# A change to a kernel

A Trainium2 kernel in raw Bass. Each change is traced through the code before it is run; then its result is given, and at the end why.

## The inputs

From the reference program:

~~~python
D_MODEL = 1024
BATCH = 1
SEQ = 1024
DEPTH = 2
DEC_BATCH = 8
DEC_SEQ = 4
PAST_LEN = 8192
PAGE_SIZE = 128
N_MIXERS = 2
BRANCH = D_MODEL
HEAD_DIM = 128
N_HEADS = BRANCH // HEAD_DIM
HEAD_DK = HEAD_DIM
HEAD_DV = HEAD_DIM
CONV_W = 3
HGRN_CHUNK = 64
N_CONV_LAYERS = (DEPTH + 1) // 2
N_HGRN_LAYERS = DEPTH // 2
RMS_EPS = 1e-6
LOG_F_FLOOR = -20.0
kernel_name = "hybrid_shortconv_hgrn2_decode_step"
_drawn_inputs = setup_inputs
def setup_inputs(seed: int = 0) -> dict:
    key = jax.random.key(seed)
    ks = jax.random.split(key, 11)
    E = BRANCH
    return {
        "x_prompt": jax.random.normal(ks[0], (BATCH, SEQ, D_MODEL), jnp.float32),
        "x_sample": jax.random.normal(ks[1], (DEC_BATCH, DEC_SEQ, D_MODEL), jnp.float32),
        "state_conv": jax.random.normal(ks[2], (N_CONV_LAYERS, DEC_BATCH, CONV_W - 1, E), jnp.float32),
        "state_hgrn": 0.5 * jax.random.normal(ks[3], (N_HGRN_LAYERS, DEC_BATCH, N_HEADS, HEAD_DK, HEAD_DV), jnp.float32),
        "norm_pre": 1.0 + 0.05 * jax.random.normal(ks[4], (DEPTH, D_MODEL), jnp.float32),
        "w_in": jax.random.normal(ks[5], (DEPTH, D_MODEL, 4 * E), jnp.float32) * D_MODEL ** -0.5,
        "conv_w": jax.random.normal(ks[6], (N_CONV_LAYERS, CONV_W, E), jnp.float32) * CONV_W ** -0.5,
        "hgrn_lb_logits": 0.5 * jax.random.normal(ks[7], (N_HGRN_LAYERS, E), jnp.float32),
        "hgrn_onorm": 1.0 + 0.05 * jax.random.normal(ks[8], (N_HGRN_LAYERS, HEAD_DV), jnp.float32),
        "w_out": jax.random.normal(ks[9], (DEPTH, E, D_MODEL), jnp.float32) * E ** -0.5,
        "norm_post": 1.0 + 0.05 * jax.random.normal(ks[10], (DEPTH, D_MODEL), jnp.float32),
    }
def setup_inputs(seed=0):
    import zlib
    import numpy as np
    out = dict(_drawn_inputs(seed))
    spreads = {}
    factors = {}
    for name, (base, spread) in spreads.items():
        noise = np.random.default_rng([zlib.crc32(name.encode()), seed]).standard_normal(out[name].shape)
        drawn = base * np.exp(spread * noise) if base else spread * noise
        out[name] = __import__('jax').numpy.asarray(drawn.astype(out[name].dtype))
    for name, factor in factors.items():
        out[name] = (out[name] * factor).astype(out[name].dtype)
    return out
~~~

## The kernel

This version passes the check below. Parts that the changes do not touch are left out, as marked.

~~~python
from contextlib import ExitStack
import concourse.bass as bass
from concourse import mybir
F32 = mybir.dt.float32
F32R = mybir.dt.float32r
U8 = mybir.dt.uint8
ALU = mybir.AluOpType
ACT = mybir.ActivationFunctionType
AX = mybir.AxisListType
P = 128
D = 1024
KT = D // P
NP = 1024
NB, NS = 8, 4
NSAMP = NB * NS
T = NP + NSAMP
CH = T // 3
NCH = 3
# ... lines 19 to 21 left out
QSCALE = float(P) ** -0.5
# ... lines 23 to 27 left out
HT, QT = T // 2, T // 4
NQ = 4
KH = KT // 2
PRODUCTS = ("m1", "m2", "m6", "m7", "m5", "m4", "m3")
ORDER2 = (4, 0, 5, 1, 6, 2, 8, 3, 7)
PARTS = 4
class Events:
    def __init__(self, sem, names):
        self.sem, self.names = sem, list(names)
        self.index = {n: k for k, n in enumerate(self.names)}
        self.cursor = 0
    def now(self, name):
        assert self.names[self.cursor % len(self.names)] == name, (name, self.names[self.cursor % len(self.names)])
        self.cursor += 1
        return self.sem
    def at(self, round_, name):
        return round_ * len(self.names) + self.index[name] + 1
def build(nc, x_prompt, x_sample, state_conv, state_hgrn, norm_pre, w_in, conv_w, lb_logits, onorm,
          w_out, norm_post, y_prompt, y_sample, conv_p, conv_s, hgrn_p, hgrn_s):
    ctx = ExitStack()
    with ctx:
        def sb(name, shape, dt=F32):
            return ctx.enter_context(nc.sbuf_tensor(name, shape, dt))
        def sem(name):
            return ctx.enter_context(nc.semaphore(name))
        REG = 2 * KT * T
        SLOT = 2 * KH * HT
# ... lines 55 to 59 left out
        arena = sb("arena", [P, ARENA])
# ... lines 61 to 69 left out
        B_OP = {"m1": operand(reg_a, 0), "m2": operand(reg_a, 1), "m6": operand(reg_a, 2), "m7": operand(reg_a, 3),
                "m5": operand(reg_b, 0), "m4": operand(reg_b, 1), "m3": operand(reg_b, 2)}
        o_raw = nc.alloc_sbuf_tensor_at("o_raw", [P, KT * T], F32, offset=reg_b_at + 4 * 3 * SLOT)
        h_raw = o_raw[:, :].rearrange("p (k t) -> p k t", k=KT)
# ... lines 74 to 107 left out
        c_acc = pl.take(T)
        c_m1 = pl.take(HT)
        c_gate = pl.take(T)
# ... lines 111 to 132 left out
        r_K = pl.take(T)
        r_Q, r_f, r_q, r_kr, r_vr, r_g = [pl.take(T) for _ in range(6)]
# ... lines 135 to 137 left out
        r_tt = sb("r_tt", [P, T // 2])
# ... lines 139 to 148 left out
        r_sq = r_Q
# ... lines 150 to 153 left out
        o_t = rows_at(5 * D + 224 + T)
        o_g = rows_at(8 * T + 64)
        o_tr = [rows_at(8 * T + 64 + (1 + i) * D) for i in range(2)]
        assert 8 * T + 64 + 3 * D <= ARENA
        def o_part(i, half):
            rows = (wraw[:, 0].rearrange("p k c -> p (k c)"), wraw[:, 1].rearrange("p k c -> p (k c)"), r_q, r_vr)[i]
            return rows[:, half * HALF:(half + 1) * HALF]
        bank = [ctx.enter_context(nc.psum_tensor(f"bank{i}", [P, 512], F32)) for i in range(8)]
        x1_dram = nc.dram_tensor("x1_scratch", (T, D), F32, kind="Internal").ap()
# ... lines 163 to 167 left out
        bank_free = [sem(f"bank_free{i}") for i in range(4)]
        pool_ev = Events(sem("pool_ev"), ["id0", "id"] + [f"m{m}{s}" for m in MASKED for s in "abc"]
                         + [f"b{g}{s}" for g in range(3) for s in "abc"] + ["d0", "d1", "d2", "qb0"])
        S_AN = Events(sem("start_act_norm"), ["sq", "sd"])
        S_AT = Events(sem("start_act_split"), ["hi"])
        S_DN = Events(sem("start_dve_norm"), ["rs", "xn"])
        S_DT = Events(sem("start_dve_split"), ["ta", "tb"])
        S_LO = Events(sem("start_dve_lo"), ["lo"])
        T_DVE = Events(sem("sums_dve"), ["t1", "t3", "l5", "l7", "t2", "t4", "l6", "l4"])
        T_ACT = Events(sem("sums_act"), ["h5", "h7", "h6", "h4"])
# ... lines 178 to 184 stand in the diff
        M_PE = Events(sem("block_product"), [f"{m}{q}" for m in PRODUCTS for q in range(2)])
        C_ACT = Events(sem("conv_act"), [f"{s}{side}{q}" for side in "ab" for s in ("m1", "u2", "m7") for q in range(2)]
                       + ["g1", "g0"])
# ... lines 188 to 194 stand in the diff
        A_PO = Events(sem("out_act"), ["s0", "s1", "sd1", "sq", "sd2"])
        V_PO = Events(sem("out_dve"), ["ms", "rs", "t0", "t1", "x1", "rs2", "xn"])
        P_TR = Events(sem("turn_pe"), ["ta", "tb"])
        V_TR = Events(sem("turn_dve"), ["ga", "gb", "lo"])
        A_TR = Events(sem("turn_act"), ["hi"])
# ... lines 200 to 206 stand in the diff
                                     "vl", "vs", "am", "as", "w2", "u2", "qb", "k3c", "kl", "w4", "c4", "u4", "w8", "c8", "u8", "w16", "c16", "u16", "w32", "c32", "u32", "ss",
                                     "sn0", "snew", "w64", "c64", "u64"]
                    + [f"s{c}" for c in range(CK)] + ["r0", "r1", "rs", "rss", "on0", "on1", "ons"])
        AR = Events(sem("rec_act"), ["vh", "vt", "kts", "os", "sqs", "kt", "sq0", "sq1", "sd", "sds"])
# ... lines 211 to 218 left out
        NW2, NW3 = NW1 + KT, NW1 + 5 * KT
        LOADED = 2 * (KT - 1)
        G_IN2 = 4 * NQ
        G_OUT2 = G_IN2 + 4 * KT * NCH
        LASTP = 2 * (KT - 1) - 1
        J0_BANK = (0, 1, 2, 7)
        X_BANKS = ((6, 7), (0, 1))
        Y_BANKS, Z_BANKS = (2, 3), (4, 5)
        def wsrc(w, col):
            return w[:, bass.ds(col, P)].rearrange("(k p) c -> p k c", p=P)
        def emptied(n):
            return n + 1
        def bank_use(n):
            return n - KT
# ... lines 233 to 239 left out
        def _(sp):
            def load_w(n, src, slot, half, guard=True):
                if guard:
                    sp.wait_ge(w_lo, n - 1)
                sp.dma_start(wraw[:, slot], src).then_inc(w_in_s[slot], 16)
            def load_input(i):
                r = rows_of(i)
                src = x_prompt[0, i * P:(i + 1) * P, :] if i < 8 else x_sample.rearrange("b s d -> (b s) d")
                sp.dma_start(st_x[i % 3][0:r, :], src).then_inc(x_in[i % 3], 16)
            load_input(0)
            for src, row, n in ((norm_pre, PRE, 2), (norm_post, POST, 2), (conv_w[0], CW, 3), (lb_logits, LBL, 1)):
                sp.dma_start(st_vec[row:row + n * KT, :], src.rearrange("l (k p) -> (l k) p", p=P)).then_inc(vec_in, 16)
# ... lines 252 to 264 left out
            def load_pair(n, side, first=False):
                p = 2 * n + side
                for slot, t in ((0, 1 + 2 * side), (1, 2 * side)):
                    src = wsrc(w_in[0], n * P + (P + COL0[t]))
# ... lines 269 to 272 left out
                    sp.dma_start(wraw[:, slot], src).then_inc(w_in_s[slot], 16)
# ... lines 274 to 313 left out
            load_w(NW3 - 1, wsrc(w_in[1], ZC + (KT - 1) * P), 1, None)
            for k in range(KT):
                load_w(NW3 + k, wrows(w_out[1], k), k % 2, None)
# ... lines 317 to 340 left out
        def _(pool):
# ... lines 342 to 356 left out
            for g in range(3):
                own = bmask[g * NSAMP:(g + 1) * NSAMP, :]
                pool.memset(own, 1.0).then_inc(pool_ev.now(f"b{g}a"), 1)
# ... lines 360 to 385 left out
        def _(pe):
# ... lines 387 to 390 left out
            for k in range(KT):
                mm = nc.tensor.transpose(bank[6][:, k * 16:(k + 1) * 16], st_row[0:16, k * P:(k + 1) * P],
                                         ident[0:16, 0:16])
                if k < NQ:
                    mm.then_inc(bank_free[k], 1)
# ... lines 396 to 409 left out
            def group(b, w, src, c, use, mid=None):
                pe.wait_ge(bank_free[b], emptied(use))
# ... lines 412 to 421 left out
            def first_group(g):
                t, q = (g % 2, g // 2) if g < 2 * NQ else (g // NQ, g % NQ)
                b = J0_BANK[g % 4]
                pe.wait_ge(bank_free[g % 4], emptied(g // 4))
# ... lines 426 to 428 left out
                cols = slice(q % 2 * QT, (q % 2 + 1) * QT)
                for k in range(KT):
                    src = B_OP[(("m1", "m4"), ("m2", "m3"))[k // KH][q // 2]]
# ... lines 432 to 454 left out
            def pair_products(j, side, first=False):
# ... lines 456 to 458 left out
                def x_free(q):
                    if not first:
                        if side == 0:
                            pe.wait_ge(C_DVE.sem, C_DVE.at(j - 2, f"u1{q}"))
                        else:
                            pe.wait_ge(O_DVE.sem, O_DVE.at(j - 2, f"acc1{q}"))
                    elif side == 0:
                        pe.wait_ge(bank_free[3], emptied(NQ))
                    else:
                        pe.wait_ge(bank_free[q], emptied(NQ))
                def y_free(q):
# ... lines 470 to 473 left out
                    else:
                        pe.wait_ge(bank_free[2], emptied(NQ))
# ... lines 476 to 484 left out
                block_product(p, "m6", X, False, lambda q: pe.wait_ge(C_ACT.sem, C_ACT.at(j - 1, f"m1{s}{q}")))
                block_product(p, "m7", Z_BANKS, True, z_free)
                block_product(p, "m5", X, False, lambda q: pe.wait_ge(C_ACT.sem, C_ACT.at(j - 1, f"u2{s}{q}")))
                if first and side == 0:
                    pe.wait_ge(T_DVE.sem, T_DVE.at(0, "l4"))
                block_product(p, "m4", Z_BANKS, False, lambda q: pe.wait_ge(C_ACT.sem, C_ACT.at(j - 1, f"m7{s}{q}")))
# ... lines 491 to 525 left out
            def first_rows(i):
                if i == 0:
                    for q in range(2):
                        pe.wait_ge(O_DVE.sem, O_DVE.at(KT - 2, f"acc1{q}"))
# ... lines 530 to 580 left out
            def rec(h, s, last):
# ... lines 582 to 584 left out
                elif s == 1:
                    for c in range(NCH):
                        pe.wait_ge(bank_free[c], emptied(bank_use(NW2) + 2 + 4 * h))
# ... lines 588 to 663 left out
            def iteration(j, last):
                base = NW2 - 1 + 4 * j
                for t in range(4):
                    runs = list(tile(base + t, (1 + t) % 2, bank_use(base + t)))
                    for c in range(NCH):
# ... lines 669 to 673 left out
            def part(n, ks):
                if ks[0] == 0:
                    if n >= NCH:
                        pe.wait_ge(part_moved, n - 2)
                    else:
                        pe.wait_ge(bank_free[n], emptied(bank_use(NW3)))
# ... lines 680 to 683 left out
            def first_parts(*ks):
                for k in ks:
                    pe.wait_ge(w_lo, NW3 + k + 1)
                    if k == 0:
                        pe.wait_ge(o_lo, KT - 1)
                    for n in range(NCH):
# ... lines 690 to 693 left out
            runs = list(tile(NW3 - 1, 1, bank_use(NW3 - 1)))
# ... lines 695 to 708 left out
            for n, i in enumerate(ORDER2):
# ... lines 710 to 713 left out
                elif n == 1:
# ... lines 715 to 718 left out
                if n == 0:
                    pe.wait_ge(o_lo, KT)
                    pe.wait_ge(w_lo, NW3 + KT)
                products(KT - 1, where, wout_tile(reg_a, KT - 1), o1, i, i < PARTS, True).then_inc(y_done, 1)
        @block.scalar
        def _(act):
            A = nc.scalar.activation
            def split_hi(s, half, used, dst=None):
                act.wait_ge(w_in_s[s], (half + LOADED) * 16)
                act.wait_ge(proj_done, used)
                A(wsplit[:, s, 0] if dst is None else dst, wraw[:, s], ACT.Copy).then_inc(w_hi, 1)
            def normalise(i):
# ... lines 731 to 734 left out
                A(reg_b[0:r, 0:D], st_x[i % 3][0:r, :], ACT.Square,
                  accum_out=small[0:r, i:i + 1]).then_inc(S_AN.now("sq"), 1)
                act.wait_ge(S_AN.sem, S_AN.at(i, "sq"))
                A(small[0:r, 16 + i:17 + i], small[0:r, i:i + 1], ACT.Sqrt, bias=eps[0:r, :],
                  scale=1.0 / D).then_inc(S_AN.now("sd"), 1)
            def first_hi(t):
                act.wait_ge(w_in_s[t % 2], 16 * (t // 2 + 1))
                if t >= 2:
                    act.wait_ge(proj_done, 2 * NQ - 1 + t % 2)
                A(wsplit[:, t % 2, 0], wraw[:, t % 2], ACT.Copy).then_inc(w_hi, 1)
            def token_hi(q):
                act.wait_ge(S_DT.sem, S_DT.at((2, 4, 6, 8)[q], "tb"))
                for kk in range(2):
                    ins = A(B_OP[(("m1", "m4"), ("m2", "m3"))[kk][q // 2]][0][:, :, q % 2 * QT:(q % 2 + 1) * QT],
                            h_raw[:, kk * KH:(kk + 1) * KH, q * QT:(q + 1) * QT], ACT.Copy)
                ins.then_inc(S_AT.now("hi"), 1)
            us = c_u[:, UL:].rearrange("p (b s) -> p b s", b=NB)
            def first_v(q):
                act.wait_ge(proj_done, 2 * q + 1)
                b = (0, 2)[q % 2]
                a, e = q * QT, min((q + 1) * QT, NP)
                ins = A(c_u[:, 2 + a:2 + e], bank[b][:, 0:e - a], ACT.Copy)
                if q == NQ - 1:
                    ins = A(us[:, :, 2:], bank[b][:, e - a:QT].rearrange("p (b s) -> p b s", b=NB), ACT.Copy)
                ins.then_inc(bank_free[b], 1)
            act.wait_ge(eps_set, 1)
            A(small[:, 47:48], eps[:, :], ACT.Sqrt)
# ... lines 762 to 777 left out
            A(st_lb[:, 1], st_lb[:, 0], ACT.Exp).then_inc(K_ACT, 1)
            first_v(2)
            first_v(3)
            def sums_hi(name, event, dst):
                act.wait_ge(T_DVE.sem, T_DVE.at(0, event))
                kk, tt = {"t1": (0, 0), "t3": (0, 1), "t2": (1, 1), "t4": (1, 0)}[event]
                if event == "t4":
                    act.wait_ge(proj_done, 4 * NQ)
                A(B_OP[dst][0], h_raw[:, kk * KH:(kk + 1) * KH, tt * HT:(tt + 1) * HT],
                  ACT.Copy).then_inc(T_ACT.now(name), 1)
            def block_hi(p, name, first=False):
                if name == "m1":
                    act.wait_ge(w_in_s[1], 16 * p + 48)
                elif name == "m4":
                    act.wait_ge(w_in_s[0], 16 * p + 48)
                elif name in ("m6", "m7", "m5", "m3"):
# ... lines 794 to 796 left out
                elif name in ("m1", "m2"):
                    act.wait_ge(proj_done, 3 * NQ)
                elif name in ("m6", "m7"):
                    act.wait_ge(proj_done, 4 * NQ)
                A(w_block(name)[0], A_RAW[name], ACT.Copy).then_inc(W_HI.now(name), 1)
            first_hi(2)
            sums_hi("h5", "t1", "m5")
            sums_hi("h7", "t3", "m7")
            first_hi(3)
            sums_hi("h6", "t2", "m6")
            for name in ("m1", "m2"):
                block_hi(0, name, True)
# ... lines 809 to 815 stand in the diff
            def move(j, what, s, banks, product, dst, guard):
                p = 2 * j - 2 + "ab".index(s)
                for q in range(2):
                    act.wait_ge(M_PE.sem, M_PE.at(p, f"{product}{q}"))
                    if q == 0 and guard is not None:
                        guard()
                    A(dst[:, q * QT:(q + 1) * QT], bank[banks[q]][:, 0:QT], ACT.Copy).then_inc(C_ACT.now(f"{what}{s}{q}"), 1)
            def conv_pair(j, side, first=False, last=False):
# ... lines 824 to 826 left out
                following = not (last and side)
                m1_free = u2_free = m7_free = None
                if side:
                    m1_free = lambda: act.wait_ge(C_DVE.sem, C_DVE.at(j - 1, "c11a1"))
                    u2_free = lambda: act.wait_ge(C_DVE.sem, C_DVE.at(j - 1, "u0"))
# ... lines 832 to 838 stand in the diff
                    block_hi(p + 1, "m1")
                    block_hi(p + 1, "m2")
                else:
                    out_hi(0)
                    for k in range(4):
                        conv_o_hi(k)
                move(j, "u2", s, X, "m6", c_gate[:, 0:HT], u2_free)
# ... lines 846 to 850 left out
                move(j, "m7", s, Z_BANKS, "m7", c_gate[:, HT:], m7_free)
                if following:
                    block_hi(p + 1, "m7")
                    block_hi(p + 1, "m5")
                else:
                    out_hi(1)
# ... lines 857 to 868 stand in the diff
                else:
                    act.wait_ge(O_DVE.sem, O_DVE.at(k - 1, "o"))
                act.wait_ge(M_PE.sem, M_PE.at(LASTP, ("m11", "m21", "m61", "m71")[k // 2]))
                A(planes(reg_a)[0][:, k], o_raw[:, k * T:(k + 1) * T], ACT.Copy).then_inc(oc_hi, 1)
            def out_hi(k):
# ... lines 874 to 876 left out
                A(wout_tile(reg_b, k)[0].rearrange("p (k c) -> p k c", k=KT), wraw[:, n % 2], ACT.Copy).then_inc(w_hi, 1)
# ... lines 878 to 888 left out
            for half in range(2):
                act.wait_ge(tail_pe, 2)
                A(c_last18[0:18, half * 512:(half + 1) * 512], bank[6 + half][0:18, :], ACT.Copy).then_inc(tail_act, 1)
            def square(src, dst, ev, name, col, r):
                A(dst[0:r, :], src, ACT.Square, accum_out=small[0:r, col:col + 1]).then_inc(ev.now(name), 1)
            def col(n, what):
                return 8 * (n % 2) + ("a", "b", "ms", "sd", "rs", "ms2", "sd2", "rs2").index(what)
            def root(n, src, dst, r, scale=1.0 / D):
                return A(small[0:r, col(n, dst):col(n, dst) + 1], small[0:r, col(n, src):col(n, src) + 1], ACT.Sqrt,
# ... lines 898 to 906 left out
            def turned_hi(i):
                r = rows_of(i)
                act.wait_ge(V_TR.sem, V_TR.at(i, "gb"))
                A(planes(reg_a)[0][:, :, i * P:i * P + r], o_tr[i % 2].rearrange("p (k t) -> p k t", k=KT)[:, :, 0:r],
                  ACT.Copy).then_inc(A_TR.now("hi"), 1)
            def evac(kind, c, done, h):
                act.wait_ge(proj_done, done)
                src = bank[c][:, 0:CH]
                cols = slice(c * CH, (c + 1) * CH)
# ... lines 916 to 924 stand in the diff
                    A(r_f[:, cols], src, ACT.Sigmoid)
                    A(r_kr[:, cols], src, ACT.Sigmoid, scale=-1.0).then_inc(bank_free[c], 1)
            for k in range(5, KT):
                out_hi(k)
            act.wait_ge(cout, 32)
            squares_y(0)
            for i in range(TT):
# ... lines 932 to 946 left out
                else:
                    evac("v", 0, G_IN2 + 1, None)
            turned_hi(TT - 1)
            def turn_hi(h):
                act.wait_ge(o_rdy, h + 1)
                A(reg_b[:, bass.ds(h * 2 * T, T)], r_o, ACT.Copy).then_inc(o_hi, 1)
            states = r_s.rearrange("p (b v) -> p b v", b=NB)
            def rec(h, s, last):
                if s == 1:
# ... lines 956 to 959 left out
                    act.dma_start(states, state_hgrn[0, :, bass.ds(h, 1)].rearrange("b h k v -> k (b h) v")).then_inc(s0_in, 16)
                    act.wait_ge(PR.sem, PR.at(h, "vt"))
                    A(v_stk[0:STK, :], bank[7][0:STK, P:2 * P], ACT.Copy).then_inc(AR.now("vh"), 1)
                    for half in range(2):
                        ins = A(r_vt[:, half * 512:(half + 1) * 512], bank[5 + half][:, :], ACT.Copy)
# ... lines 965 to 967 left out
                elif s == 4:
                    act.wait_ge(PR.sem, PR.at(h, "kst"))
                    act.wait_ge(pool_rec, h + 1)
                    A(kv_stk[0:STK, CK * P:], bank[7][0:STK, 0:P], ACT.Copy).then_inc(AR.now("kts"), 1)
                elif s == 5:
                    act.wait_ge(PR.sem, PR.at(h, "os"))
                    A(r_os[0:NSAMP, :], bank[7][0:NSAMP, 0:P], ACT.Copy).then_inc(AR.now("os"), 1)
                    act.wait_ge(AR.sem, AR.at(h, "os"))
                    A(bank[7][0:NSAMP, P:2 * P], r_os[0:NSAMP, :], ACT.Square,
                      accum_out=small[0:NSAMP, CK:CK + 1]).then_inc(AR.now("sqs"), 1)
                elif s == 7:
                    act.wait_ge(VR.sem, VR.at(h, "snew"))
                    act.dma_start(hgrn_s[0, :, bass.ds(h, 1)].rearrange("b h k v -> k (b h) v"), states).then_inc(s0_out, 16)
                elif s == 8:
                    act.wait_ge(PR.sem, PR.at(h, "kt"))
                    for half in range(2):
                        ins = A(r_kt[:, half * 512:(half + 1) * 512], bank[5 + half][:, :], ACT.Copy)
                    ins.then_inc(AR.now("kt"), 1)
                elif s == 10:
                    act.wait_ge(PR.sem, PR.at(h, "o1"))
                    for half in range(2):
                        A(r_sq[:, half * 512:(half + 1) * 512], bank[3 + half][:, :], ACT.Square).then_inc(AR.now(f"sq{half}"), 1)
                    act.wait_ge(VR.sem, VR.at(h, "r1"))
                    A(small[:, 16:16 + CK], small[:, 0:CK], ACT.Sqrt, bias=eps[:, :], scale=1.0 / P).then_inc(AR.now("sd"), 1)
                    A(small[0:NSAMP, 16 + CK:17 + CK], small[0:NSAMP, CK:CK + 1], ACT.Sqrt, bias=eps[0:NSAMP, :],
                      scale=1.0 / P).then_inc(AR.now("sds"), 1)
                    act.wait_ge(VR.sem, VR.at(h, f"s{CK - 1}"))
                    act.dma_start(hgrn_p[0, 0, bass.ds(h, 1)].rearrange("h k v -> k (h v)"),
                                  r_s[:, (CK - 1) * P:]).then_inc(sp_out, 16)
            for n, (i, c) in enumerate(FIRST):
# ... lines 998 to 1001 left out
                if n:
                    evac("vqf"[i], c, G_IN2 + n + 1, None)
# ... lines 1004 to 1007 left out
            def iteration(j, last):
                for t, kind in enumerate("qzvf"):
                    for c in range(NCH):
                        if c == 0:
                            split_hi(t % 2, 2 * j + (NW2 + t) // 2 + 1, G_IN2 - 3 + 3 * t + 12 * j)
                        evac(kind, c, G_IN2 - 3 + 3 * t + c + 1 + 12 * j, j - 1)
# ... lines 1014 to 1017 left out
            def move_parts(first, last):
                for n in range(first, last):
                    act.wait_ge(part_done, n + 1)
                    A(o_part(n // 2, n % 2), bank[n % 3][:, :], ACT.Copy).then_inc(part_moved, 1)
            def split_out(k):
                split_hi(k % 2, (NW3 + k) // 2 + 1, G_OUT2, wout_tile(reg_a, k)[0].rearrange("p (k c) -> p k c", k=KT))
            split_hi(0, NW3 // 2 + 1, G_OUT2 - 3)
            for s in range(12):
                if 2 <= s < 5:
                    evac("z", s - 2, G_OUT2 - 3 + s - 1, None)
# ... lines 1028 to 1030 left out
                if s == 9:
                    act.wait_ge(w_lo, NW3 + KT)
# ... lines 1033 to 1038 left out
            def squares_2(n):
# ... lines 1040 to 1045 left out
                for half in range(2):
                    if i < PARTS:
                        act.wait_ge(V_Y.sem, V_Y.at(i, f"y{half}"))
                    src = o_part(i, half) if i < PARTS else bank[2 * (n % 4) + half]
                    square(src[0:r, :], o_n[n % 2][:, half * HALF:(half + 1) * HALF], A_P2,
# ... lines 1051 to 1057 left out
        def _(dve):
# ... lines 1059 to 1079 left out
            def token_lo(q):
                dve.wait_ge(S_AT.sem, S_AT.at(q, "hi"))
                cols = slice(q % 2 * QT, (q % 2 + 1) * QT)
                for kk in range(2):
                    op = B_OP[(("m1", "m4"), ("m2", "m3"))[kk][q // 2]]
                    ins = V.tensor_tensor(op[1][:, :, cols], h_raw[:, kk * KH:(kk + 1) * KH, q * QT:(q + 1) * QT],
                                          op[0][:, :, cols].bitcast(F32), ALU.subtract)
# ... lines 1087 to 1089 left out
            def first_u(q):
                dve.wait_ge(proj_done, 2 * q + 2)
                dve.wait_ge(bank_free[2 * q % 4], emptied(2 * q // 4 + 1))
                b = J0_BANK[(2 * q + 1) % 4]
                a, e = q * QT, min((q + 1) * QT, NP)
                ins = V.tensor_tensor(c_u[:, 2 + a:2 + e], c_u[:, 2 + a:2 + e], bank[b][:, 0:e - a], ALU.mult)
                if q == NQ - 1:
                    ins = V.tensor_tensor(us[:, :, 2:], us[:, :, 2:], bank[b][:, e - a:QT].rearrange("p (b s) -> p b s", b=NB),
                                          ALU.mult)
                ins.then_inc(bank_free[(2 * q + 1) % 4], 1)
# ... lines 1100 to 1104 left out
            for i in range(9):
# ... lines 1106 to 1108 left out
                for half, name in enumerate(("ta", "tb")):
                    dve.wait_ge(S_PE.sem, S_PE.at(i, name))
                    src = bank[((3, 4), (5, 6))[i % 2][half]][:, :].rearrange("p (k t) -> p k t", k=4)[:, :, 0:r]
                    g = cst[:, PRE + 4 * half:PRE + 4 * half + 4].unsqueeze(2).broadcast_to([P, 4, r])
                    V.tensor_tensor(h_raw[:, 4 * half:4 * half + 4, i * P:i * P + r], src, g, ALU.mult).then_inc(S_DT.now(name), 1)
# ... lines 1114 to 1133 left out
            def taps(j, ev, round_):
                V.tensor_copy(us[:, :, 0:2], c_st[:, bass.ds(j * 2 * NB, 2 * NB)]
                              .rearrange("p (b w) -> p b w", b=NB)).then_inc(ev.now("st"), 1)
                for w in range(3):
                    ins = V.tensor_copy(c_w[:, w:w + 1], cst[:, bass.ds(j + CW + w * KT, 1)])
# ... lines 1139 to 1148 left out
                V.tensor_copy(c_last[:, bass.ds(j * 18, 2)], c_u[:, NP:NP + 2])
                V.tensor_copy(c_last[:, bass.ds(j * 18 + 2, 16)].rearrange("p (b w) -> p b w", b=NB),
                              us[:, :, NS:]).then_inc(ev.now("last"), 1)
            B11, B12 = h_raw[:, 0:KH, 0:HT], h_raw[:, 0:KH, HT:]
            B21, B22 = h_raw[:, KH:, 0:HT], h_raw[:, KH:, HT:]
            def sums_lo(name, hi_name, src, dst):
                dve.wait_ge(T_ACT.sem, T_ACT.at(0, hi_name))
                V.tensor_tensor(B_OP[dst][1], src, B_OP[dst][0].bitcast(F32), ALU.subtract).then_inc(T_DVE.now(name), 1)
            def block_sums(p, *names):
                for name in names:
# ... lines 1159 to 1162 left out
                    elif name == "s1":
                        dve.wait_ge(W_LO.sem, W_LO.at(p, "s3"))
                        ins = V.tensor_tensor(A21, A21, A22, ALU.add)
                    elif name == "s2":
# ... lines 1167 to 1183 left out
            for c in (1, 3):
                dve.wait_ge(bank_free[c], emptied(2))
# ... lines 1186 to 1190 left out
            for q in range(NQ):
                dve.wait_ge(proj_done, 2 * NQ + q + 1)
                cols = slice(q * QT, (q + 1) * QT)
                V.tensor_tensor(c_acc[:, cols], bank[J0_BANK[q]][:, 0:QT], c_acc[:, cols], ALU.mult).then_inc(bank_free[q], 1)
            dve.wait_ge(T_DVE.sem, T_DVE.at(0, "l7"))
            V.tensor_tensor(B22, B22, B11, ALU.subtract).then_inc(T_DVE.now("t2"), 1)
            dve.wait_ge(T_DVE.sem, T_DVE.at(0, "t2"))
            V.tensor_tensor(B21, B21, B22, ALU.subtract).then_inc(T_DVE.now("t4"), 1)
            sums_lo("l6", "h6", B22, "m6")
# ... lines 1200 to 1209 stand in the diff
                dve.wait_ge(bank_free[q], emptied(NQ))
            V.tensor_tensor(o_raw[:, 0:T], o_raw[:, 0:T], c_acc, ALU.mult).then_inc(F_DVE.now("o"), 1)
            def combine(j, what, s, moved, product, banks, dst, src):
                p = 2 * j - 2 + "ab".index(s)
                for q in range(2):
                    dve.wait_ge(C_ACT.sem, C_ACT.at(j - 1, f"{moved}{s}{q}"))
                    dve.wait_ge(M_PE.sem, M_PE.at(p, f"{product}{q}"))
                    cols = slice(q * QT, (q + 1) * QT)
                    V.tensor_tensor(dst[:, cols], src[:, cols], bank[banks[q]][:, 0:QT],
                                    ALU.add).then_inc(C_DVE.now(f"{what}{s}{q}"), 1)
            def conv_o_lo(k):
                dve.wait_ge(oc_hi, k + 1)
                hi, lo = planes(reg_a)
                V.tensor_tensor(lo[:, k], o_raw[:, k * T:(k + 1) * T], hi[:, k].bitcast(F32), ALU.subtract).then_inc(oc_lo, 1)
# ... lines 1224 to 1226 left out
            def last_half(j):
                for q in range(2):
                    dve.wait_ge(M_PE.sem, M_PE.at(2 * j - 1, f"m3{q}"))
                    cols = slice(HT + q * QT, HT + (q + 1) * QT)
                    V.tensor_tensor(c_acc[:, cols], bank[X_BANKS[1][q]][:, 0:QT], c_acc[:, cols],
                                    ALU.mult).then_inc(O_DVE.now(f"acc1{q}"), 1)
# ... lines 1233 to 1240 stand in the diff
                s = "ab"[side]
                X = X_BANKS[side]
                following = not (last and side)
                if side == 0:
# ... lines 1245 to 1250 left out
                else:
                    for q in range(2):
                        dve.wait_ge(M_PE.sem, M_PE.at(p - 1, f"m3{q}"))
                        a, e = HT + q * QT, min(HT + (q + 1) * QT, NP)
                        bk = bank[X_BANKS[0][q]]
                        ins = V.tensor_tensor(c_u[:, 2 + a:2 + e], bk[:, 0:e - a], c_gate[:, a:e], ALU.mult)
                        if q:
                            ins = V.tensor_tensor(us[:, :, 2:], bk[:, e - a:QT].rearrange("p (b s) -> p b s", b=NB),
                                                  c_gate[:, e:].rearrange("p (b s) -> p b s", b=NB), ALU.mult)
# ... lines 1260 to 1265 left out
                    V.tensor_tensor(c_acc[:, 0:HT], c_acc[:, 0:HT], c_m1, ALU.mult).then_inc(C_DVE.now("acc0"), 1)
# ... lines 1267 to 1275 left out
                combine(j, "c22", s, "m7", "m5", X, c_gate[:, HT:], c_gate[:, HT:])
# ... lines 1277 to 1281 left out
                combine(j, "c21", s, "u2", "m4", Z_BANKS, c_gate, c_gate)
                if side == 0:
                    dve.wait_ge(C_DVE.sem, C_DVE.at(j - 1, "c21a1"))
                    V.tensor_tensor(c_u[:, 2:2 + HT], c_u[:, 2:2 + HT], c_gate[:, 0:HT], ALU.mult).then_inc(C_DVE.now("u0"), 1)
# ... lines 1286 to 1302 left out
            def scaled_y(n, r, V_ev, A_ev, sources, x_ready):
# ... lines 1304 to 1308 left out
                for half in range(2):
                    part = slice(half * HALF, (half + 1) * HALF)
# ... lines 1311 to 1315 left out
            def turned(i):
# ... lines 1317 to 1321 left out
                for half, (name, g_name) in enumerate((("ta", "ga"), ("tb", "gb"))):
                    dve.wait_ge(P_TR.sem, P_TR.at(i, name))
                    src = bank[6 + half][:, :].rearrange("p (k t) -> p k t", k=4)[:, :, 0:r]
                    first = PRE + KT + 4 * half
                    g = cst[:, first:first + 4].unsqueeze(2).broadcast_to([P, 4, r])
                    V.tensor_tensor(dst[:, 4 * half:4 * half + 4, 0:r], src, g, ALU.mult).then_inc(V_TR.now(g_name), 1)
# ... lines 1328 to 1360 left out
            def level(h, m):
# ... lines 1362 to 1365 left out
                _, qr = pairs(r_Q[:, 0:NP], m)
# ... lines 1367 to 1371 left out
                if m >= 32:
                    for i in range(64 // m):
                        rows, cols = slice(2 * i * m, (2 * i + 1) * m), slice((2 * i + 1) * m, (2 * i + 2) * m)
                        dst = r_am[rows, :].rearrange("p (c t) -> p c t", c=CK)[:, :, cols]
# ... lines 1376 to 1385 left out
            def every(ap, n, i):
                return ap.rearrange("p (b n) -> p b n", n=n)[:, :, i]
            def prepare(h):
                V.tensor_copy(lbh[:, :].unsqueeze(2), lb[:, :, bass.ds(h, 1)]).then_inc(VR.now("lb"), 1)
                for c in range(NCH):
# ... lines 1391 to 1397 stand in the diff
                dve.wait_ge(VR.sem, VR.at(h, "fa"))
                V.tensor_scalar(r_f, r_f, F_FLOOR, None, ALU.max).then_inc(VR.now("f"), 1)
                dve.wait_ge(VR.sem, VR.at(h, "f"))
                V.tensor_tensor(r_tt[:, :], every(r_f, 2, 0), every(r_f, 2, 1), ALU.mult).then_inc(VR.now("tt"), 1)
            def gate(h):
                dve.wait_ge(ot_done, h + 1)
                for a, b, src in ((0, 512, bank[5][:, :]), (512, NP, bank[6][:, :]), (NP, T, bank[7][:, 256:256 + NSAMP])):
                    ins = V.scalar_tensor_tensor(r_o[:, a:b], src, cst[:, ONRM:ONRM + 1], r_g[:, a:b], ALU.mult, ALU.mult)
                ins.then_inc(o_rdy, 1)
            def turn_lo(h):
                dve.wait_ge(o_hi, h + 1)
                V.tensor_tensor(reg_b[:, bass.ds(h * 2 * T + T, T)], r_o, reg_b[:, bass.ds(h * 2 * T, T)].bitcast(F32),
                                ALU.subtract).then_inc(o_lo, 1)
            def rec(h, s, last):
                inv_f = r_am[:, 0:T // 2].rearrange("p (b two) -> p b two", two=2)
                inv_t = r_am[:, T // 2:3 * T // 4]
# ... lines 1414 to 1419 left out
                elif s == 1:
                    dve.wait_ge(VR.sem, VR.at(h, "rt"))
                    for ap, i, factor, name in ((r_Q, 0, inv_f[:, :, 0], "q0"), (r_Q, 2, every(r_f, B4, 2), "q2"),
                                                (r_Q, 3, every(r_tt[:, :], 2, 1), "q3"),
# ... lines 1424 to 1428 left out
                    third = slice(2 * NSAMP, 3 * NSAMP)
# ... lines 1430 to 1434 left out
                elif s == 3:
# ... lines 1436 to 1444 left out
                    four = [ap.rearrange("p (b n) -> p b n", n=B4) for ap in (r_Q, r_K)]
                    for i, ap in enumerate(four):
                        ins = V.tensor_tensor(ap, ap, every(r_tt[:, :], 2, i).unsqueeze(2).broadcast_to([P, T // B4, B4]),
# ... lines 1448 to 1452 left out
                    V.tensor_copy(r_qb[:, :].rearrange("p (b s) -> p b s", b=NB)[:, :, 0:NS],
                                  r_Q[:, NP:].rearrange("p (b s) -> p b s", b=NB)).then_inc(VR.now("qb"), 1)
# ... lines 1455 to 1457 left out
                elif 4 <= s <= 6:
                    if s == 4:
                        dve.wait_ge(AR.sem, AR.at(h, "kts"))
                        second = slice(NSAMP, 2 * NSAMP)
# ... lines 1462 to 1464 left out
                elif s == 7:
# ... lines 1466 to 1476 left out
                elif s == 9:
                    dve.wait_ge(PR.sem, PR.at(h, "u"))
                    dve.wait_ge(s0_out, h * 16 + 16)
                    for c in range(CK):
                        cols = slice(c * P, (c + 1) * P)
                        src = bank[5 + c // 4][:, (c % 4) * P:(c % 4 + 1) * P]
                        if c == 0:
                            ins = V.tensor_copy(r_s[:, cols], src)
                        else:
                            dve.wait_ge(VR.sem, VR.at(h, f"s{c - 1}"))
                            ins = V.scalar_tensor_tensor(r_s[:, cols], r_s[:, (c - 1) * P:c * P], r_tt[:, c * 64:c * 64 + 1],
                                                         src, ALU.mult, ALU.add)
                        ins.then_inc(VR.now(f"s{c}"), 1)
                elif s == 10:
# ... lines 1491 to 1499 left out
                    for half in range(2):
                        V.tensor_tensor(r_kt[:, half * 512:(half + 1) * 512].rearrange("p (c v) -> p c v", c=4),
                                        bank[3 + half][:, :].rearrange("p (c v) -> p c v", c=4),
                                        small[:, 32 + 4 * half:36 + 4 * half].unsqueeze(2).broadcast_to([P, 4, P]),
# ... lines 1504 to 1519 stand in the diff
            def iteration(j, last):
# ... lines 1521 to 1530 stand in the diff
            iteration(1, None)
            with dve.Fori(2, KT) as j:
                iteration(j, j - 2)
# ... lines 1534 to 1545 stand in the diff
            for n, i in enumerate(ORDER2):
                r = rows_of(i)
                if n:
                    dve.wait_ge(V_P2.sem, V_P2.at(n - 1, "x"))
                sources = [bank[2 * (n % 4) + half] for half in range(2)]
# ... lines 1551 to 1561 left out
def kernel(**inputs):
# ... lines 1563 to 1567 left out
    for name in _INS:
        a = _np.ascontiguousarray(inputs[name])
        arrays[f"in_{name}"] = a
        args.append(nc.dram_tensor(f"in_{name}", a.shape, F32, kind="ExternalInput").ap())
    for i, shape in enumerate(_OUTS):
        args.append(nc.dram_tensor(f"out_{i}", shape, F32, kind="ExternalOutput").ap())
# ... lines 1574 to 1576 left out
~~~

## The check

Each version is built for the chip and then run in the instruction-level simulator with its race detector on. The run must end, and the outputs must be finite and agree with the reference within bounds. A version can fail by a data race, a semaphore race, a deadlock, NaN or inf, wrong values, a read of memory that it has not written, or a refusal by the build. The simulator fills memory that was never written with NaN and refuses most reads of bytes that still belong to an earlier tile.

## Change 1, to the kernel above

~~~diff
--- before.py
+++ after.py
@@ -178,7 +178,6 @@
         S_PE = Events(sem("start_pe"), ["ta", "tb"])
         eps_set = sem("eps_set")
         K_PE, K_DVE, K_ACT = sem("const_pe"), sem("const_dve"), sem("const_act")
-        F_ACT = Events(sem("first_act"), [f"g{q}" for q in range(NQ)])
         F_DVE = Events(sem("first_dve"), ["st", "cw", "a0", "a1", "a2", "last", "o"])
         W_HI = Events(sem("block_hi"), PRODUCTS)
         W_LO = Events(sem("block_lo"), ["s3", "s1", "m1", "m2", "s2", "s4", "m6", "m7", "m5", "m4", "m3"])
@@ -188,7 +187,7 @@
         PAIR = [f"c{x}{{}}{q}" for x in ("11", "22", "21") for q in range(2)]
         C_DVE = Events(sem("conv_dve"), [n.format("a") for n in PAIR] + ["u0", "u10", "u11", "st", "cw", "a0", "a1", "a2", "last"]
                        + [n.format("b") for n in PAIR[0:2]] + ["acc0"] + [n.format("b") for n in PAIR[2:]])
-        O_DVE = Events(sem("conv_out_dve"), ["acc10", "acc11", "oz", "o"])
+        O_DVE = Events(sem("conv_out_dve"), ["acc10", "acc11", "o"])
         oc_hi, oc_lo = sem("conv_o_hi"), sem("conv_o_lo")
         tail_pe, tail_act = sem("state_pe"), sem("state_act")
         y_done, w_used, part_done, part_moved = sem("y_done"), sem("w_out_used"), sem("part_done"), sem("part_moved")
@@ -200,7 +199,6 @@
         A_P2 = Events(sem("out2_act"), ["s0", "s1", "sd1"])
         V_P2 = Events(sem("out2_dve"), ["ms", "rs", "t0", "t1", "x"])
         V_Y = Events(sem("out2_sum"), ["y0", "y1"])
-        q_sig, z_sig = sem("q_sig"), sem("z_sig")
         PR = Events(sem("rec_pe"), ["vt", "dg", "L4", "kst", "L8", "os", "L16", "us", "L32", "L64",
                                     "kt", "u", "o0", "o1"])
         VR = Events(sem("rec_dve"), ["lb", "v3", "qc", "k", "fa", "f", "tt", "rf", "rt", "q0", "q2", "q3", "k0", "k2", "k3",
@@ -809,7 +807,7 @@
             for q in range(NQ):
                 act.wait_ge(proj_done, 3 * NQ + q + 1)
                 act.wait_ge(T_DVE.sem, T_DVE.at(0, "t2"))
-                A(o_raw[:, q * QT:(q + 1) * QT], bank[J0_BANK[q]][:, 0:QT], ACT.Sigmoid).then_inc(F_ACT.now(f"g{q}"), 1)
+                A(o_raw[:, q * QT:(q + 1) * QT], bank[J0_BANK[q]][:, 0:QT], ACT.Silu).then_inc(bank_free[q], 1)
             for name in ("m6", "m7", "m5", "m4"):
                 block_hi(0, name, True)
             sums_hi("h4", "t4", "m4")
@@ -832,7 +830,7 @@
                     m7_free = lambda: act.wait_ge(C_DVE.sem, C_DVE.at(j - 1, "u11"))
                 elif not first:
                     m1_free = lambda: act.wait_ge(C_DVE.sem, C_DVE.at(j - 2, "acc0"))
-                    u2_free = m7_free = lambda: act.wait_ge(O_DVE.sem, O_DVE.at(j - 2, "oz"))
+                    u2_free = m7_free = lambda: act.wait_ge(C_ACT.sem, C_ACT.at(j - 2, "g0"))
                 block_hi(p, "m3", first and side == 0)
                 move(j, "m1", s, X, "m1", c_m1, m1_free)
                 if following:
@@ -857,12 +855,12 @@
                     conv_o_hi(6)
                 if side:
                     act.wait_ge(C_DVE.sem, C_DVE.at(j - 1, "c22b1"))
-                    A(o_raw[:, bass.ds(j * T + HT, HT)], c_gate[:, HT:], ACT.Sigmoid).then_inc(C_ACT.now("g1"), 1)
+                    A(o_raw[:, bass.ds(j * T + HT, HT)], c_gate[:, HT:], ACT.Silu).then_inc(C_ACT.now("g1"), 1)
                 if following:
                     block_hi(p + 1, "m4")
                 if side:
                     act.wait_ge(C_DVE.sem, C_DVE.at(j - 1, "c21b1"))
-                    A(o_raw[:, bass.ds(j * T, HT)], c_gate[:, 0:HT], ACT.Sigmoid).then_inc(C_ACT.now("g0"), 1)
+                    A(o_raw[:, bass.ds(j * T, HT)], c_gate[:, 0:HT], ACT.Silu).then_inc(C_ACT.now("g0"), 1)
             def conv_o_hi(k):
                 if k == 0:
                     act.wait_ge(F_DVE.sem, F_DVE.at(0, "o"))
@@ -916,9 +914,9 @@
                 if kind == "q":
                     if h is not None and c == 0:
                         act.wait_ge(VR.sem, VR.at(h, "qc"))
-                    A(r_q[:, cols], src, ACT.Sigmoid).then_inc(q_sig, 1)
+                    A(r_q[:, cols], src, ACT.Silu).then_inc(bank_free[c], 1)
                 elif kind == "z":
-                    A(r_g[:, cols], src, ACT.Sigmoid).then_inc(z_sig, 1)
+                    A(r_g[:, cols], src, ACT.Silu).then_inc(bank_free[c], 1)
                 elif kind == "v":
                     A(r_vr[:, cols], src, ACT.Copy).then_inc(bank_free[c], 1)
                 else:
@@ -1200,10 +1198,6 @@
             block_sums(0, "s3", "s1")
             block_lo(0, "m1", "m2")
             block_sums(0, "s2", "s4")
-            for q in range(NQ):
-                dve.wait_ge(F_ACT.sem, F_ACT.at(0, f"g{q}"))
-                cols = slice(q * QT, (q + 1) * QT)
-                V.tensor_tensor(o_raw[:, cols], bank[J0_BANK[q]][:, 0:QT], o_raw[:, cols], ALU.mult).then_inc(bank_free[q], 1)
             block_lo(0, "m6", "m7", "m5", "m4")
             sums_lo("l4", "h4", B21, "m4")
             for q in range(NQ):
@@ -1233,8 +1227,6 @@
             def gated(j):
                 own = o_raw[:, bass.ds(j * T, T)]
                 dve.wait_ge(C_ACT.sem, C_ACT.at(j - 1, "g0"))
-                V.tensor_tensor(own, own, c_gate, ALU.mult).then_inc(O_DVE.now("oz"), 1)
-                dve.wait_ge(O_DVE.sem, O_DVE.at(j - 1, "oz"))
                 V.tensor_tensor(own, own, c_acc, ALU.mult).then_inc(O_DVE.now("o"), 1)
             def conv_pair(j, side, first=False, last=False):
                 p = 2 * j - 2 + side
@@ -1391,7 +1383,7 @@
                     dve.wait_ge(bank_free[c], emptied(bank_use(NW2) + 3 + 4 * h))
                 V.tensor_copy(r_vt[:, CK * P:CK * P + STK].rearrange("p (g t) -> p g t", g=3),
                               r_vr[:, NP:].unsqueeze(1).broadcast_to([P, 3, NSAMP])).then_inc(VR.now("v3"), 1)
-                V.tensor_copy(r_Q, r_q).then_inc(VR.now("qc"), 1)
+                V.tensor_scalar(r_Q, r_q, QSCALE, None, ALU.mult).then_inc(VR.now("qc"), 1)
                 dve.wait_ge(VR.sem, VR.at(h, "lb"))
                 V.tensor_scalar(r_K, r_kr, lbh[:, 1:2], None, ALU.mult).then_inc(VR.now("k"), 1)
                 V.tensor_scalar(r_f, r_f, lbh[:, 1:2], lbh[:, 0:1], ALU.mult, ALU.add).then_inc(VR.now("fa"), 1)
@@ -1504,16 +1496,7 @@
                                         ALU.mult).then_inc(VR.now(f"on{half}"), 1)
                     V.tensor_scalar(r_kt[0:NSAMP, CK * P:], r_os[0:NSAMP, :], small[0:NSAMP, 32 + CK:33 + CK], None,
                                     ALU.mult).then_inc(VR.now("ons"), 1)
-            def evac(kind, c, j):
-                sig, buf = (q_sig, r_q) if kind == "q" else (z_sig, r_g)
-                cols = slice(c * CH, (c + 1) * CH)
-                dve.wait_ge(sig, 3 * j + (c + 1))
-                V.scalar_tensor_tensor(buf[:, cols], buf[:, cols], QSCALE if kind == "q" else 1.0, bank[c][:, 0:CH],
-                                       ALU.mult, ALU.mult).then_inc(bank_free[c], 1)
-            evac("q", 0, 0)
-            evac("q", 1, 0)
             split_lo(NW2 + 3, 0)
-            evac("q", 2, 0)
             split_lo(NW2 + 4, 1)
             for k in range(3):
                 dve.wait_ge(stored[k], 48)
@@ -1521,10 +1504,6 @@
                 prepare(j - 1)
                 for t, kind in enumerate("qzvf"):
                     for c in range(NCH):
-                        if kind == "q":
-                            evac("q", c, j)
-                        elif kind == "z":
-                            evac("z", c, j - 1)
                         rec(j - 1, 3 * t + c, last)
                         if c == 0:
                             split_lo(4 * j + (NW2 + t + 1), t % 2)
@@ -1534,12 +1513,12 @@
             prepare(KT - 1)
             split_lo(NW3 + 1, 0)
             for s in range(12):
-                if 2 <= s < 5:
-                    evac("z", s - 2, KT - 1)
                 rec(KT - 1, s, KT - 2)
                 for k in SPLIT_OUT.get(s, ()):
                     hi, lo = [w.rearrange("p (k c) -> p k c", k=KT) for w in wout_tile(reg_a, k)]
                     split_lo(NW3 + k + 1, k % 2, lo, hi)
+            for c in range(NCH):
+                dve.wait_ge(bank_free[c], emptied(bank_use(NW3)))
             gate(KT - 1)
             turn_lo(KT - 1)
             dve.wait_ge(g_in, 32)
~~~

### Trace

1. Hunks in order.
- `F_ACT` goes.
- `O_DVE` loses "oz" and becomes acc10, acc11, o.
- `q_sig` and `z_sig` go.
- Layer 0: ACT writes Silu of `bank[J0_BANK[q]]` to `o_raw` and increments `bank_free[q]`.
- `u2_free`/`m7_free` wait for `C_ACT` "g0" instead of "oz".
- g1 and g0 become Silu of `c_gate`.
- `evac` q and z on ACT become Silu and increment `bank_free[c]`.
- DVE's four layer-0 products go.
- `gated` loses the product with `c_gate` and the wait on "oz".
- `prepare` scales `r_q` by QSCALE into `r_Q`.
- DVE's `evac` and all its calls go.
- A wait on `bank_free[0..2]` is added before `gate(KT - 1)`.

2. Arithmetic. Old: sigmoid(x) times x, for q also times QSCALE. New: Silu(x), with QSCALE in `V.tensor_scalar(r_Q, r_q, QSCALE, None, ALU.mult)`. `r_qb` copies from `r_Q`, so it gets the scale too. Layer 0 held sigmoid(z)*z, then times `c_acc`; now Silu(z), then times `c_acc`. In `gated`, sigmoid(c_gate)*c_gate*c_acc equals Silu(c_gate)*c_acc. The values agree. The operands are legal: ACT reads PSUM or SBUF and writes fp32 SBUF, and DVE's scaling is SBUF to SBUF. Silu is one of the engine's listed functions.

3. Does `bank_free` keep its counts in layer 0? The constant transpose gives 1, uses 0, 1 and 2 give 4, and the product into `c_acc` is the third of these. ACT waits `proj_done >= 3 * NQ + q + 1`, and PE wrote use 3 only after `emptied(3)` = 4. Silu makes 5. DVE waits `emptied(NQ)` = 5 for each q before `o_raw[:, 0:T] * c_acc`. Count 5 includes the `c_acc` increment, so both operands are complete. ACT's overwrite of head 0 of `h_raw` still waits for "t2", whose own issue waited for "l7". Closed.

4. Does `prepare(h)` see a complete `r_q`? It waits `emptied(bank_use(NW2) + 3 + 4 * h)`. With `emptied(n)` = n+1 and the initial 1, that is the count after use NW2+2+4h. For h = 0 it covers v, q and f of FIRST. For h = 1 it covers q at NW2+3, z at +4, v at +5 and f at +6. For h = 7 it covers the f tile of the last iteration. Each count needs every earlier increment, so ACT's q write has finished. ACT's next q write waits `VR.at(h, "qc")` at c == 0, and that event stays on the new scaling instruction. Closed in both directions.

5. Does `gate` see a complete `r_g`? z of head j-1 is evacuated in iteration j, before v and f of head j. The call of `gate(last)` inside `rec` is left out. `rec(j - 1, s, last)` with `last` = j-2 stands after `prepare(j - 1)`. That wait covers z of head j-2 by the numbers of step 4. For j = 7 and for `rec(KT - 1, s, KT - 2)` the same holds. The last z is use NW3-1, and the added loop waits `emptied(bank_use(NW3))`, the count after it. It stands before `gate(KT - 1)`, which closes the read. ACT overwrote `r_g` at the same places before with Sigmoid, so no new overwrite exists; the `turn_hi` calls with their `o_rdy` waits are partly left out.

6. Deadlock question: does ACT wait for its own "g0" too early? Pair j side 0 waits `C_ACT.at(j - 2, "g0")`, the round of head j-1, which ACT issued at the end of that head's side 1. Head 1 is `first` and takes no guard. For j = 2 it is round 0, already issued. Does it protect `c_gate`? Its readers were DVE's combines, DVE's u1 products and the Silus. g0 is issued after `C_DVE.at(j - 1, "c21b1")`, the last event of that list, which lies behind u10 and u11. DVE's "oz" read of `c_gate` is gone. Closed.

7. The waits that went with "oz". Old `gated`: wait g0; product into own, increment "oz"; wait `O_DVE.at(j - 1, "oz")`; product with `c_acc`. For j = 1 the old wait value was 0*4+3 = 3, so it also required acc10 and acc11. Those events come from `last_half`: `V.tensor_tensor(c_acc[:, cols], bank[X_BANKS[1][q]][:, 0:QT], c_acc[:, cols], ALU.mult).then_inc(O_DVE.now(f"acc1{q}"), 1)`. The event list puts both before "o", so `last_half(j)` is issued before `gated(j)`. The new `gated` waits only for `C_ACT` "g0" and then reads all of `c_acc`.

8. Does g0 imply acc11? ACT issues g0 after "c21b1", and that combine needs product m4 of side b. `last_half` waits for `m3` of block 2j-1, which follows m4 in PRODUCTS. So g0 can fire before acc10 is even issued, and it orders neither acc10 nor acc11, the last writes to `c_acc[:, HT:]`. With j = 1, acc11 writes `c_acc[:, HT+QT:T]` and the next product reads 0:T on the same engine, with no wait for count 2.

9. Is DVE's program order enough? The Trainium skill's VectorE page says that its drain does not make a same-engine read-after-write safe, and that a semaphore is needed. The kernel keeps to this: `dve.wait_ge(VR.sem, VR.at(h, "fa"))` between two DVE operations on `r_f`, and a wait on each `s{c - 1}`. One intervening operation is reported to hide staleness on silicon, but it is not a completion edge.

10. Could work between `last_half` and `gated` supply the edge? Their call sites (inside 1245 to 1250 and 1286 to 1302) are left out. In the old code ACT's moves u2 and m7 of the next side a waited for "oz", so `gated` had to precede `c22` of that side; of that side's combines only c11 could fit between. It waits for the m1 move and for a product of side a. The m1 move waits for "acc0", and `x_free` on side 0 waits for u1; `y_free` is partly left out. Printed PE waits on acc1 are in side 1's `x_free` and `first_rows`, both later or separate. For the last head `first_rows(0)` makes PE wait for acc1, but DVE's `gated` does not wait for that PE work on any printed line. An explicit acc11 wait could stand in the unseen lines.

11. Same check on the low half: `acc0` belongs to `C_DVE`, and c22b and c21b events follow it; g0 waited for c21b1, count above acc0. That half is ordered. Only the upper half is open.

12. Weighing. Values, counts, `r_q`, `r_g`, `c_gate` and layer 0 hold. The fault is the lost completion edge from acc10/acc11 to the product "o", present for each head from 1 to 7. A race detector should report it whatever the timing, unless a left-out line waits for acc11. The forecast is a data race on `c_acc`, with that unseen line as the main doubt.

Verdict before the run: it fails with a data race (chance of passing: 30 in 100).

### Result

The version failed with a data race.

~~~text
RaceCondition: Single-core race (core 0)
READ(arena) without proper synchronization with prior op WRITE(arena) which is DVE instruction #152, but this READ is only synchronized with DVE instructions through #150.
Prior Instruction I-5538 : DVE TensorTensor wait:S[block_product]>=R[DVE_tmp_5535] out=[dt.float32@arena_set+6098:[[11800, 128], [1, 264]]] in=[dt.float32@bank0_set:[[512, 128], [1, 264]], dt.float32@arena_set+6098:[[11800, 128], [1, 264]]] op=AluOpType.mult  update:S[conv_out_dve]++1
Current Instruction I-5560 : DVE TensorTensor out=[dt.float32@o_raw_49_set:R[DVE_tmp_5565][[8448, 128], [1, 1056]]] in=[dt.float32@o_raw_49_set:R[DVE_tmp_5565][[8448, 128], [1, 1056]], dt.float32@arena_set+5570:[[11800, 128], [1, 1056]]] op=AluOpType.mult  update:S[conv_out_dve]++1
~~~

## Trying a fix

Steps 7 and 8 found it. Instruction #152, writing 264 columns at arena+6098, is "acc10" (`c_acc` starts at 5570, plus 528); I-5560 is the "o" product, synchronized only through #150. Waiting for "acc11" in `gated` covers both upper quarters and needs no removed event.

~~~diff
--- before.py
+++ after.py
@@ -1228,4 +1228,5 @@
                 own = o_raw[:, bass.ds(j * T, T)]
                 dve.wait_ge(C_ACT.sem, C_ACT.at(j - 1, "g0"))
+                dve.wait_ge(O_DVE.sem, O_DVE.at(j - 1, "acc11"))
                 V.tensor_tensor(own, own, c_acc, ALU.mult).then_inc(O_DVE.now("o"), 1)
             def conv_pair(j, side, first=False, last=False):
~~~

With three events a round, the wait value is 3*(j - 1) + 2, which is 2 for head 1. Both increments stand earlier in DVE order, so the wait cannot deadlock and it orders both writes before the read. The low half is already behind "c21b1" and "g0". The remaining risk is a second race in the recurrent layer, where the removed DVE evacuations also carried waits that left-out lines may have used. Chance of passing: 80 in 100.

The patched version passed the check.

The pass bears out that the "acc11" wait cures the fault: it puts both upper products before the read, though the patched version was not run on a chip. Every Silu of the change stays. The forecast's worry about the recurrent layer, which rested on left-out lines, did not come true in this check.

## Why change 1 failed

The rule comes from the Trainium skill's VectorE page: the drain does not make a same-engine read-after-write safe. Before the change, the wait on "oz" protected these lines: "oz" followed "acc10" and "acc11" in `O_DVE`, so its count needed both writes as well.

Harm on a chip is unclear (not run). That page measured stale reads right behind a writer. Here another product, likely "acc11", follows the named write, and the read reaches its own last columns late.

The trace in hindsight. The forecast was right, by the true cause, and steps 7 and 8 decided it. Step 6 is incomplete: it lists the readers of `c_gate` without DVE's "u0" product, which reads `c_gate[:, 0:HT]`. That event also stands before "c21b1" in `C_DVE`, so the conclusion of the step holds.

Step 8 dwelt on acc11, while the message names acc10; step 12 names both. Step 10 rested on left-out call sites, and the run settled its doubt: no unseen wait for acc11 stood before the read. The trace named no second fault. Its reasons on `r_q`, `r_g` and `c_gate` agree with the pass of the patched version, which adds the one wait.

To carry over. When a fused function removes an intermediate operation, list every earlier increment that the wait on its event also covered. Check that each later read of those buffers, on the same engine too, still has a wait that reaches the last write, directly or through another event. Check too that each later overwrite from another engine is still ordered after the last read.
